# A change to a kernel

A Trainium2 kernel in raw Bass. Each change is traced through the code before it is run; then its result is given, and at the end why.

## The inputs

From the reference program:

~~~python
D_MODEL = 1024
BATCH = 1
SEQ = 1024
DEPTH = 2
GRID_W = 64
CTX_LEN = 256
HEAD_DIM = 64
CONV_W = 256
CONV_GROUPS = 4
CONV_K = 3
RET_HEADS = 6
RET_W = RET_HEADS * HEAD_DIM
NA_HEADS = 6
NA_W = NA_HEADS * HEAD_DIM
MIX_W = CONV_W + RET_W + NA_W
RET_CHUNK = 128
WIN_H = 8
WIN_W = 16
ROPE_BASE = 10000.0
LN_EPS = 1e-5
DEEPNORM_ALPHA = (2 * DEPTH) ** 0.25
DEEPNORM_BETA = (8 * DEPTH) ** -0.25
PROJ_SPLITS = (RET_W, RET_W, NA_W, NA_W,
               RET_W, RET_W, NA_W, NA_W,
               CONV_W, CONV_W, CONV_W, CONV_W)
PROJ_W = sum(PROJ_SPLITS)
KV_W = 2 * RET_W + 2 * NA_W
F32 = jnp.float32
DEPTH_2 = 1
POOL_WINDOWS = (2, 4, 8, 16)
POOL_GROUPS = len(POOL_WINDOWS)
POOL_WIDTH = D_MODEL // 2
POOL_GROUP_DIM = POOL_WIDTH // POOL_GROUPS
RNN_WIDTH = D_MODEL
RNN_HEADS = 16
RNN_HEAD_DIM = RNN_WIDTH // RNN_HEADS
RNN_CONV = 4
LRU_C = 8.0
D_FF = 3 * D_MODEL
FFN_CONV = 3
PLE_DIM = 256
N_BRANCH = 2
RMS_EPS = 1e-6
IN_POOL = POOL_WIDTH
IN_RNN_X = RNN_WIDTH
def setup_inputs(seed=0):
    out = dict(first_inputs(seed))
    for name, value in second_inputs(seed + 1).items():
        if name != "x":
            out[name + "_2"] = value
    return out
def setup_inputs(seed=0):
    import zlib
    import numpy as np
    out = dict(_drawn_inputs(seed))
    spreads = {}
    factors = {'ctx': 3.256,
     'b_mod': 8.0,
     'conv_b': 51.425,
     'na_rpb': 64.0,
     'ln_g': 3.363,
     'b_rg_gates_2': 46.684,
     'ffn_conv_b_2': 5.164,
     'g_ple_gate_2': 22.815,
     'g_ple_post_2': 11.574,
     'ln_b': 7.24,
     'g_mix_pre_2': 3.297,
     'g_mix_post_2': 3.754,
     'pool_scale_2': 4.236,
     'conv_b_2': 2.668,
     'g_ffn_pre_2': 2.691,
     'g_ffn_post_2': 3.88}
    for name, (base, spread) in spreads.items():
        noise = np.random.default_rng([zlib.crc32(name.encode()), seed]).standard_normal(out[name].shape)
        drawn = base * np.exp(spread * noise) if base else spread * noise
        out[name] = __import__('jax').numpy.asarray(drawn.astype(out[name].dtype))
    for name, factor in factors.items():
        out[name] = (out[name] * factor).astype(out[name].dtype)
    return out
~~~

## The kernel

This version passes the check below. Parts that the changes do not touch are left out, as marked.

~~~python
from contextlib import ExitStack
import numpy as np
import concourse.bass as bass
from concourse import mybir
F32 = mybir.dt.float32
F32R = mybir.dt.float32r
ALU = mybir.AluOpType
ACT = mybir.ActivationFunctionType
AX = mybir.AxisListType
P = 128
D = 1024
KD = D // P
SEQ = 1024
CTX = 256
T1 = CTX + SEQ
NT = T1 // P
NC = CTX // P
HD = 64
PAIRS = 3
RET_W = NA_W = 2 * HD * PAIRS
GRID_W, WIN_H, WIN_W = 64, 8, 16
ROWS = SEQ // GRID_W
QT = SEQ // P
# ... lines 24 to 28 left out
ROW_LOC, ROW_CTX = NEAR * BLK_W, CTX // ROWS
# ... lines 30 to 60 left out
HALVES = [(slice(768, T1), [(768, 0, 512)], 5, 7), (slice(0, 768), [(0, 0, 512), (512, 512, 256)], 1, 4)]
MEANS = 6
HEAD_BANK = [0, 3, 1, 3, 1, 3]
LAST = [(slice(CTX, CTX + 512), slice(0, 512)), (slice(CTX + 512, T1), slice(512, SEQ))]
# ... lines 65 to 90 left out
BACK = [1, 0] + list(range(NT - 1, NC, -1))
STATE_AT = [lambda n: n - 1, lambda n: 0 if n == 0 else NT - n]
def o_groups(layer, pair):
    return 3 * (3 * layer + pair)
# ... lines 95 to 104 left out
        self.eng, self.sem, self.n, self.j, self.per, self.m = eng, sem, 0, None, 0, 0
# ... lines 106 to 113 left out
    def link(self, ins):
        self.step(ins)
        self.eng.wait_ge(self.sem, self.count())
# ... lines 117 to 122 left out
def build_kernel(nc, xT, cT, modw, vecs, mats, ropes, rets, bias, s8, s4, s2, rgw, poolw, pooltab, pT, outT):
    V, A, T, G = nc.vector, nc.scalar, nc.tensor, nc.gpsimd
    with ExitStack() as ctx:
        arena = ctx.enter_context(nc.sbuf_tensor("arena", [P, 53208], F32))
        base = 229344 - 53208 * 4
        def at(name, word, shape, dt=F32):
            size = int(np.prod(shape[1:]))
            assert word + size <= 53208, name
            return nc.alloc_sbuf_tensor_at(name, shape, dt, offset=base + 4 * word)
        W_A, W_B, W_C = 0, 2 * KD * T1, 3 * KD * T1
# ... lines 133 to 135 left out
        h_hi = at("h_hi", W_A, [P, KD, T1], F32R)
        h_lo = at("h_lo", W_A + KD * T1, [P, KD, T1], F32R)
        Y = at("Y", W_B, [P, KD, T1])
        QK = at("QK", W_C, [P, 6, T1])
        Vt = at("Vt", W_C + 6 * T1, [P, NT, 3 * P])
        W_CT = W_C + 6 * T1 + NT * 3 * P
# ... lines 142 to 153 left out
        W_YNA = W_B + 5 * T1
        VT = at("VT", W_YNA, [P, 3, T1])
        ST = at("ST", W_YNA, [P, 2, NT, HD])
        SD = [at("SD0", W_YNA + T1, [P, 2, 4 * P]), at("SD1", W_CT + 2 * T1, [P, 2, 4 * P])]
        qw = [at("qw0", W_B + 1536, [P, 2, 4 * P]), at("qw1", W_YNA + T1 + 1024, [P, 2, 4 * P])]
        kw = at("kw", W_CT, [P, 2, NT, P])
        hn_tmp = at("hn_tmp", W_B, [P, 2, T1])
# ... lines 161 to 166 left out
        ev = at("ev", W_C, [P, 4, T1])
        convu = at("convu", W_C + 4 * T1, [P, T1 + 4])
        convo = at("convo", W_C + 5 * T1 + 8, [P, T1 + 2])
        xin = at("xin", W_C, [P, KD, T1])
        stage = at("stage", W_C + 8 * T1, [P, 3, T1])
# ... lines 172 to 200 left out
        raw = [at(f"raw{s}", W_RING + 1024 * s, [P, KD * P]) for s in range(2)]
        bias_slot = [[biasA[:, 0, :], biasA[:, 1, :]], [biasB0[:], raw[0][:]]]
        w_hi = [at(f"w_hi{s}", W_RING + 2048 + 1024 * s, [P, KD * P], F32R) for s in range(2)]
        w_lo = [at(f"w_lo{s}", W_RING + 4096 + 1024 * s, [P, KD * P], F32R) for s in range(2)]
        cm = at("cm", W_SMALL, [P, 3, P])
        vec = at("vec", W_SMALL + 384, [P, NVEC])
        w = W_SMALL + 384 + (NVEC + 7) // 8 * 8
        cact = at("cact", w, [P, 3, KD * 2])
        mod = at("mod", w + 48, [P, 48, 2])
        lg = at("lg", w + 144, [P, 44])
        lru_c = at("lru_c", w + 192, [P, 2, 8])
        wk = at("wk", w + 208, [P, 12])
        gch = at("gch", w + 224, [P, 6])
        st = at("st", w + 232, [P, 2, 8])
        pool_zero = at("pool_zero", w + 248, [P, 8])
# ... lines 216 to 221 stand in the diff
            at_ = 4 * (i % 2) + 2 * (i // 4)
            return modfirst[i % 4 // 2][:, at_:at_ + 2, :]
        def vcol(name, i, n=1):
            o, size = VEC[name]
            assert i + n <= size
            return vec[:, o + i:o + i + n]
        ps = ctx.enter_context(nc.psum_tensor("ps", [P, 8 * 512], F32))
        BANK = 512
        x_saved = nc.dram_tensor("x_saved", [KD, P, T1], F32).ap()
        sems = {}
        def sem(name):
            sems[name] = ctx.enter_context(nc.semaphore(name))
            return sems[name]
        raw_loaded = [sem("raw_loaded0"), sem("raw_loaded1")]
        zero_set = sem("zero_set")
        hi_done, split_done = sem("hi_done"), sem("split_done")
        slab_done, evac_done = sem("slab_done"), sem("evac_done")
        const_in, x_in, mod_in = sem("const_in"), [sem(f"x_in{i}") for i in range(4)], [sem(f"mod_in{i}") for i in range(8)]
        modring_in = [sem("modring_in0"), sem("modring_in1")]
        cact_ready, mod_used = sem("cact_ready"), sem("mod_used")
        mod_clear, mod_copied, mod_turned, mod_added = (sem("mod_clear"), sem("mod_copied"), sem("mod_turned"),
                                                        sem("mod_added"))
        sp_tmp, sp_hi, sp_lo = sem("sp_tmp"), sem("sp_hi"), sem("sp_lo")
        dve_step, act_step = sem("dve_step"), sem("act_step")
        tab_in, rot_ready, rope_done = sem("tab_in"), sem("rot_ready"), sem("rope_done")
        vt_ready, vt_used = sem("vt_ready"), sem("vt_used")
        kt_ready, kt_used = sem("kt_ready"), sem("kt_used")
        lg_ready, dtab, wtab = sem("lg_ready"), sem("dtab"), sem("wtab")
# ... lines 250 to 257 stand in the diff
        rinv_ready, pv_ready, y_used = sem("rinv_ready"), sem("pv_ready"), sem("y_used")
        bias_clear = sem("bias_clear")
        conv_done = sem("conv_done")
        xr_in, xs_out = sem("xr_in"), sem("xs_out")
        xh_in, tail_half, h_free = sem("xh_in"), sem("tail_half"), sem("h_free")
        xa_in, conv_u = sem("xa_in"), sem("conv_u")
        stat_sq, stat_used, std_ready = sem("stat_sq"), sem("stat_used"), sem("std_ready")
        xn_ready, sq_added = sem("xn_ready"), sem("sq_added")
        gate_ready = sem("gate_ready")
        inv_ready, rs_ready, scale_ready = sem("inv_ready"), sem("rs_ready"), sem("scale_ready")
        lx_res, lx_sum, lx_mean, lx_diff = sem("lx_res"), sem("lx_sum"), sem("lx_mean"), sem("lx_diff")
        lx_sq, lx_add, lx_var, lx_std = sem("lx_sq"), sem("lx_add"), sem("lx_var"), sem("lx_std")
        lx_inv, lx_spread, lx_norm = sem("lx_inv"), sem("lx_spread"), sem("lx_norm")
        mx_sq, mx_x, mx_add, mx_sum = sem("mx_sq"), sem("mx_x"), sem("mx_add"), sem("mx_sum")
        mx_std, mx_inv, mx_spread = sem("mx_std"), sem("mx_inv"), sem("mx_spread")
        gelu_done = sem("gelu_done")
# ... lines 274 to 296 left out
        def na_units(l):
            return [(j, t) for j in range(PAIRS) for t in NA_ORDER + list(range(QT, na_tiles(l)))]
        def na_base(l):
            return 0 if l == 0 else PAIRS * na_tiles(0)
# ... lines 301 to 307 left out
        def bias_loads(l, slot):
            return [(m, j, t) for m in range(l + 1) for j in range(PAIRS) for t in (1, 0, QT - 1)
# ... lines 310 to 313 left out
        def load_bias(eng, l, j, t):
            slot = bias_slot_of(j, t)
            for x, nx in BIAS_ROWS:
                k0 = 2 * min(max(x - 2, 0), QT - KEYT) * GRID_W
                b = (PAIRS * l + j) * QT + x
# ... lines 319 to 336 left out
        def _(sp):
            def load(g, s, array, place, k):
                sp.dma_start(raw[s][:, :k * P], array[bass.ds(place, 1)].rearrange("a p n -> p (a n)"))\
# ... lines 340 to 353 left out
            def biases(l):
                units, ub = na_units(l), na_base(l)
                for j in range(PAIRS):
# ... lines 357 to 364 left out
                    if j + 1 < PAIRS:
# ... lines 366 to 383 left out
        def _(pool):
# ... lines 385 to 387 left out
            def split(s, k, g):
                n = k * P
                G.tensor_tensor(w_hi[s][:, :n], raw[s][:, :n], zero.to_broadcast([P, n]), ALU.add).then_inc(hi_done, 1)
                pool.wait_ge(hi_done, g + 1)
                G.tensor_tensor(w_lo[s][:, :n], raw[s][:, :n], w_hi[s][:, :n].bitcast(F32), ALU.subtract)\
                    .then_inc(split_done, 1)
            def weighted_queries(l):
                pool.wait_ge(wtab, l + 1)
                pool.wait_ge(rope_done, 6 * l + 7)
                pool.wait_ge(vt_ready, 6 * l + 3)
                for p in range(PAIRS):
                    q = o_groups(l, p)
                    for i, (n0, cnt) in enumerate(OUT_TILES[l]):
                        if i != 1 and q + i:
                            pool.wait_ge(o_ready, q + (1 if i else 0))
                        qs = QK[:, 3 + p, n0 * P:(n0 + cnt) * P].rearrange("p (t f) -> p t f", f=P)
                        for d in range(2):
                            last = G.tensor_tensor(qw[i % 2][:, d, :cnt * P].rearrange("p (t f) -> p t f", f=P), qs,
                                                   WQ[:, d, p, :].unsqueeze(1).to_broadcast([P, cnt, P]), ALU.mult)
# ... lines 407 to 425 left out
        HN_SEGS = [[(0, 512), (512, 512), (1024, 256)], [(CTX, 512), (CTX + 512, 512)]]
        HN_AT = [[1, 6, 11], [1, 8]]
        @block.tensor
        def _(pe):
            def keep_busy(bank, n):
                for _ in range(n):
                    T.matmul(ps[:, bank * BANK:bank * BANK + 3 * P].rearrange("p (x f) -> p x f", f=P), ones, cm[:],
                             start=True, stop=True)
            def slab(g, s, hi, lo, k_n, segs, slot, ready=None, first=False, between=None, order=None, bank=None, idle=0,
# ... lines 435 to 446 left out
                for x, k in enumerate(order or range(k_n)):
# ... lines 448 to 450 left out
                    for wt, xx, n in ((w_hi, hi, 0), (w_hi, lo, 1), (w_lo, hi, 2)):
                        for t0, c0, size in segs:
                            last = T.matmul(ps[:, o + c0:o + c0 + size], wt[s][:, kk], xx[:, k, t0:t0 + size],
# ... lines 454 to 468 left out
            def first_pair(g, hi, lo, name, idle, lag=3, segs=(SEC, SEC), slot=2, dead=0, freed=None):
                def part(s, k):
                    o = s * slot * BANK
                    for wt, xx, n in ((w_hi, hi, 0), (w_hi, lo, 1), (w_lo, hi, 2)):
                        for t0, c0, size in segs[s]:
                            last = T.matmul(ps[:, o + c0:o + c0 + size], wt[s][:, k * P:(k + 1) * P],
# ... lines 475 to 491 left out
            def modulation(base, chunks):
                for k in range(KD):
                    for m, weights in chunks:
                        q, c = 32 * (m % 4), base + P * (m // 4)
                        last = T.matmul(ps[q:q + 2, c:c + P], cact[:, 2, 2 * k:2 * k + 2],
# ... lines 497 to 499 left out
            def turn_modulation(n, cols):
                pe.wait_ge(mod_copied, n + 4)
                for x, c in enumerate(cols):
                    last = T.transpose(ps[:, c:c + P], mod_row[n][:, x * P:(x + 1) * P], ident)
                last.then_inc(mod_turned, 1)
            pe.wait_ge(mod_clear, 1)
            def first_modulation(q):
# ... lines 507 to 513 left out
                T.transpose(ps[:, 6 * BANK:6 * BANK + P], mod_row[0][:, q * P:(q + 1) * P], ident).then_inc(mod_turned, 1)
            def first_part(s, k):
                for wt, xx, n in ((w_hi, h_hi, 0), (w_hi, h_lo, 1), (w_lo, h_hi, 2)):
                    for t0, c0, size in FULL:
                        o = s * 3 * BANK + c0
                        last = T.matmul(ps[:, o:o + size], wt[s][:, k * P:(k + 1) * P], xx[:, k, t0:t0 + size],
# ... lines 520 to 533 left out
            for l in range(2):
# ... lines 535 to 552 left out
                def turn_values(unit, base):
                    if unit % 3:
                        pe.wait_ge(vt_used, unit)
                    for n in range(NT):
                        last = T.transpose(ps[:, base * BANK + n * P:base * BANK + (n + 1) * P],
                                           VT[:, unit % 3, n * P:(n + 1) * P], ident)
                    last.then_inc(vt_ready, 1)
                def turn_pair_keys(p, gi):
# ... lines 561 to 564 left out
                    else:
# ... lines 566 to 568 left out
                        if gi == 0:
                            pe.wait_ge(sd_ready, o_groups(l, p))
                    for t in range(cnt):
                        b = bank * BANK + t * P
                        last = T.transpose(ps[:, b:b + P], QK[:, p, (n0 + t) * P:(n0 + t + 1) * P], ident)
                    last.then_inc(kt_ready, 1)
                for c in range(6):
                    def beside(k):
# ... lines 577 to 585 left out
                        if c == 5 and k == 6:
                            pe.wait_ge(vt_used, 6 * l + 3)
# ... lines 588 to 590 left out
                    if c == 4:
                        pe.wait_ge(vt_used, 6 * l + 2)
                    slab(g0 + 6 + c, c % 2, h_hi, h_lo, KD, (FULL, part)[c % 2], 3, between=beside)
                pe.wait_ge(evac_done, g0 + 12)
                def own_scores(p, i):
                    n0, cnt = OUT_TILES[l][i]
                    if i:
                        pe.wait_ge(sd_ready, o_groups(l, p) + i)
# ... lines 599 to 602 left out
                    for t in range(cnt):
                        n = n0 + t
                        for a in range(2):
                            r = slice(HD * a, HD * (a + 1))
                            b = (4 + a) * BANK + t * P
                            last = T.matmul(ps[:, b:b + P], QK[r, p, n * P:(n + 1) * P],
                                            QK[r, 3 + p, n * P:(n + 1) * P], start=True, stop=True)
                    last.then_inc(sc_ready, 1)
                def outputs(p, i):
                    n0, cnt = OUT_TILES[l][i]
                    q = o_groups(l, p) + i
                    if q >= 2:
                        pe.wait_ge(o_used, q - 1)
# ... lines 616 to 620 left out
                    for t in range(cnt):
# ... lines 622 to 624 left out
                        for x, d in enumerate(terms):
                            for a in range(2):
                                r = slice(HD * a, HD * (a + 1))
                                T.matmul(ps[r, c:c + P], ST[r, d, STATE_AT[d](n), :], qw[i % 2][r, d, t * P:(t + 1) * P],
                                         start=(t == 0 and x == 0), stop=False, skip_group_check=True)
                    for t in range(cnt):
                        n = n0 + t
                        c = (6 + q % 2) * BANK + t * P
                        for a in range(2):
                            last = T.matmul(ps[HD * a:HD * (a + 1), c:c + P],
                                            Vt[:, n, p * P + HD * a:p * P + HD * (a + 1)],
# ... lines 636 to 638 left out
                for p in range(PAIRS):
# ... lines 640 to 643 left out
                    for d in range(2):
                        for x, n in enumerate(BACK if d else range(NT - 1)):
                            for a in range(2):
                                c = 2 * d * BANK + x * HD
                                last = T.matmul(ps[HD * a:HD * (a + 1), c:c + HD], kw[:, d, n, HD * a:HD * (a + 1)],
                                                Vt[:, n, p * P + HD * a:p * P + HD * (a + 1)], start=True, stop=True,
                                                skip_group_check=True)
                        last.then_inc(u_ready, 1)
                    own_scores(p, 1)
                    outputs(p, 0)
                    own_scores(p, 2)
                    outputs(p, 1)
                    if p < PAIRS - 1:
                        turn_pair_keys(p + 1, 0)
                        turn_pair_keys(p + 1, 1)
                    outputs(p, 2)
                    if p < PAIRS - 1:
                        turn_pair_keys(p + 1, 2)
                hsegs = HN_SEGS[l]
                nu = len(hsegs)
                with pe.Fori(0, PAIRS) as j:
                    for s in range(2):
# ... lines 666 to 675 stand in the diff
                                             start=True, stop=True).then_inc(hn_var, 1)
                        slab(j * 2 + (g0 + G_NA + s), s, h_hi, h_lo, KD, FULL, 3, between=norms)
                def values(k):
                    if k == 2:
                        pe.wait_ge(evac_done, g0 + G_NA + 6)
                    if k in (2, 4, 6):
                        turn_values(6 * l + 3 + (k - 2) // 2, 3)
                slab(g0 + G_NA + 6, 0, h_hi, h_lo, KD, part, 3, between=values)
                pe.wait_ge(vt_used, 6 * l + 6)
                slab(g0 + G_NA + 7, 1, h_hi, h_lo, KD, part, 3)
                with pe.Fori(1, 3) as j:
                    for s in range(2):
                        slab(j * 2 + (g0 + G_NA + 6 + s), s, h_hi, h_lo, KD, part, 3)
                pe.wait_ge(evac_done, g0 + G_NA + 12)
                units, ub = na_units(l), na_base(l)
                def scores(i):
# ... lines 692 to 696 left out
                    heads = [slice(HD * a, HD * (a + 1)) for a in range(2)]
                    q0 = CTX + t * P if t < QT else (t - QT) * P
                    if t < QT:
# ... lines 700 to 704 left out
                        for c, size, k0 in parts:
                            for a, r in enumerate(heads):
                                o = 2 * a * BANK + c
                                last = T.matmul(ps[:, o:o + size], QK[r, 3 + j, q0:q0 + P], QK[r, j, k0:k0 + size],
                                                start=True, stop=True)
                    else:
                        for a, r in enumerate(heads):
                            last = T.matmul(ps[:, 2 * a * BANK:2 * a * BANK + CTX], QK[r, 3 + j, q0:q0 + P],
                                            QK[r, j, :CTX], start=True, stop=True)
                    last.then_inc(s_ready, 1)
                def turn_keys(i):
# ... lines 716 to 718 left out
                    for x, (a, _, p) in enumerate(tiles):
# ... lines 720 to 726 left out
                        last = T.transpose(ps[:, o:o + P], p, ident)
                        if x % 4 == 3 or x == len(tiles) - 1:
                            last.then_inc(pt_ready, 1)
                def apply(i):
# ... lines 731 to 738 left out
                    for x in range(half):
                        for a in range(2):
                            n = tiles[a * half + x][1]
                            T.matmul(ps[HD * a:HD * (a + 1), o:o + P], Vt[:, n, j * P + HD * a:j * P + HD * (a + 1)],
                                     turned_tile(a * half + x), start=(x == 0), stop=(x == half - 1), skip_group_check=True)
                    pe.wait_ge(rinv_ready, ub + i + 1)
                    for a in range(2):
                        last = T.matmul(ps[HD * a:HD * (a + 1), o + P:o + 2 * P],
                                        st[:, i % 2, 6 + a:7 + a].to_broadcast([P, HD]), ident, start=True, stop=True,
# ... lines 748 to 771 left out
                if l == 0:
                    def mean(h):
                        segs = HALVES[h][1]
                        pe.wait_ge(lx_sum, h + 1)
                        for t0, c0, size in segs:
                            last = T.matmul(ps[:, MEANS * BANK + c0:MEANS * BANK + c0 + size], ones, y_sum[:, t0:t0 + size],
                                            start=True, stop=True)
                        last.then_inc(lx_mean, 1)
                    def variance(h):
                        cs, _, bank, _ = HALVES[h]
                        pe.wait_ge(lx_add, 7 * (h + 1))
                        for t in range((cs.stop - cs.start) // P):
                            last = T.matmul(ps[:, bank * BANK + t:bank * BANK + t + 1],
# ... lines 785 to 787 left out
                    def spread(h):
                        cs, _, _, bank = HALVES[h]
                        pe.wait_ge(lx_inv, h + 1)
                        for t in range((cs.stop - cs.start) // P):
                            c = bank * BANK + t * P
                            last = T.transpose(ps[:, c:c + P], rc[:, 1, t:t + 1].to_broadcast([P, P]), ident)
# ... lines 794 to 823 left out
                def last_mean(h):
                    pe.wait_ge(lx_sum, 3 + h)
                    T.matmul(ps[:, MEANS * BANK:(MEANS + 1) * BANK], ones, sum_last[:, LAST[h][1]], start=True, stop=True)\
                        .then_inc(lx_mean, 1)
                def last_columns(h, at_):
                    for t in range(4):
                        c0 = LAST[h][1].start + t * P
                        last = T.matmul(ps[:, VARIANCE * BANK + at_ + t:VARIANCE * BANK + at_ + t + 1], sum_last[:, c0:c0 + P], ones[:, 0:1],
                                        start=True, stop=True, skip_group_check=True)
                    return last
                def last_rows(first, bank):
                    for t in range(4):
                        c = bank * BANK + t * P
                        last = T.transpose(ps[:, c:c + P], rc[:, 1, first + t:first + t + 1].to_broadcast([P, P]), ident)
# ... lines 838 to 871 left out
            def rnn_gate_maps(c, place):
                def maps(k):
# ... lines 874 to 881 left out
                    for m in range(2):
                        for t0, c0, size in SEC:
                            last = T.matmul(ps[:, (4 + 2 * m) * BANK + c0:(4 + 2 * m) * BANK + c0 + size],
# ... lines 885 to 903 left out
            def pool_map(c):
                def maps(k):
# ... lines 906 to 910 left out
                    for t0, c0, size in SEC:
                        last = T.matmul(ps[:, 4 * BANK + c0:4 * BANK + c0 + size], C2[:, 15, c * P:(c + 1) * P],
# ... lines 913 to 922 left out
            def token_means(m, total, bank=4):
                pe.wait_ge(sq_added, m)
                for t in range(SEQ // P):
                    last = T.matmul(ps[:, bank * BANK + t:bank * BANK + t + 1], total[:, t * P:(t + 1) * P], ones[:, 0:1],
                                    start=True, stop=True, skip_group_check=True)
                last.then_inc(stat_used, 1)
            def spread_inverse(n, bank):
                pe.wait_ge(inv_ready, n)
                for t in range(SEQ // P):
                    c = bank * BANK + t * P
                    last = T.matmul(ps[:, c:c + P], rc[:, 1, t:t + 1].to_broadcast([P, P]), ident, start=True, stop=True,
# ... lines 934 to 986 left out
            for t0, c0, size in SEC:
                for k in range(KD):
                    for wt, xx, n in ((w_hi, g_hi, 0), (w_hi, g_lo, 1), (w_lo, g_hi, 2)):
                        last = T.matmul(ps[:, 2 * BANK + c0:2 * BANK + c0 + size], wt[1][:, k * P:(k + 1) * P],
# ... lines 991 to 998 left out
        def xcols(l):
            return slice(0 if l == 0 else CTX, T1)
        @block.scalar
        def _(act):
# ... lines 1003 to 1045 left out
            for l in range(2):
# ... lines 1047 to 1052 left out
                def evac_part(g, dst, func=ACT.Copy, scale=1.0):
                    evac(g, dst[:, skip:], T1 - skip, 3, func, scale)
# ... lines 1055 to 1061 left out
                for c in range(3):
                    for s in range(2):
# ... lines 1064 to 1066 left out
                        if l == 1:
                            if s == 0:
                                evac(g0 + 2 * c, QK[:, c, HALVES[1][0]], 768, 3, scale=HD ** -0.5)
                            else:
                                evac(g0 + 2 * c + 1, QK[:, 3 + c, CTX:768], 512, 3)
# ... lines 1072 to 1075 left out
                        elif s == 0:
                            evac(g0 + 2 * c, QK[:, c, :], T1, 3, scale=HD ** -0.5)
                        else:
                            evac_part(g0 + 2 * c + 1, QK[:, 3 + c, :])
                if l == 0:
                    act.wait_ge(mod_used, MOD_FIRST + 8)
                    A.activation(mod_row[1][:], ps[:, 6 * BANK:6 * BANK + 256], ACT.Copy).then_inc(mod_copied, 1)
                def evac_values(unit, base):
                    act.wait_ge(vt_ready, unit + 1)
                    c = unit % 3
                    A.activation(Vt[:, :, c * P:(c + 1) * P],
                                 ps[:, base * BANK:base * BANK + T1].rearrange("p (t f) -> p t f", f=P), ACT.Copy)\
                        .then_inc(vt_used, 1)
                def partners(c):
                    act.wait_ge(evac_done, g0 + 6)
                    if l == 0 and c == 0:
                        act.wait_ge(mod_added, 5)
                    act.wait_ge(rope_done, 6 * l + c + 1)
                    for q in (32, 0, 96, 64):
                        last = A.activation(ps[q ^ 32:(q ^ 32) + 32, 6 * BANK:8 * BANK], QK[q:q + 32, c, CTX:], ACT.Copy)
                    last.then_inc(rot_ready, 1)
                if l:
# ... lines 1098 to 1108 stand in the diff
                        partners(3)
                    else:
                        partners(5)
                    evac_part(g0 + 7 + 2 * c, Y[:, 2 + c, :], ACT.Silu)
                    if c == 1:
                        partners(4)
                    if c == 0:
                        act.wait_ge(dtab, l + 1)
                        lgl = lg[:, 18 * l:18 * l + 18]
                        A.activation(Dm[:], dtmp[:], ACT.Exp)
                        for d in range(2):
                            for p in range(PAIRS):
                                x = 12 + 3 * d + p
                                A.activation(WQ[:, d, p, :], ret_const[:, 2 + d, :], ACT.Exp, scale=lgl[:, x:x + 1])
                        own.link(A.activation(wk[:], wk[:], ACT.Exp))
                        A.activation(gch[:], lgl[:, 12:18], ACT.Exp, scale=float(P)).then_inc(wtab, 1)
                        partners(1)
                        partners(2)
                for p in range(PAIRS):
                    for i, (n0, cnt) in enumerate(OUT_TILES[l]):
                        act.wait_ge(o_ready, o_groups(l, p) + i + 1)
                        b = (6 + (o_groups(l, p) + i) % 2) * BANK
# ... lines 1131 to 1136 stand in the diff
                        o = s * 3 * BANK
                        A.activation(dst[:, j, :CTX], ps[:, o:o + CTX], ACT.Copy)
                        A.activation(dst[:, j, CTX:].rearrange("p (c r) -> p r c", r=ROWS),
                                     ps[:, o + CTX:o + T1].rearrange("p (r c) -> p r c", r=ROWS), ACT.Copy)\
                            .then_inc(evac_done, 1)
                    for u, (c0, size) in enumerate(HN_SEGS[l]):
# ... lines 1143 to 1155 stand in the diff
                for c in range(3):
                    evac_values(6 * l + 3 + c, 3)
                act.wait_ge(bias_clear, 2 * l + 1)
                load_bias(act, l, 0, 1)
                for c in range(3):
                    act.wait_ge(slab_done, ga + 6 + 2 * c + 1)
                    if l == 0:
                        A.activation(QK[:, 3 + c, :CTX], ps[:, 0:CTX], ACT.Copy, scale=HD ** -0.5)
                    A.activation(by_blocks(QK[:, 3 + c, CTX:]),
                                 ps[:, CTX - skip:T1 - skip].rearrange("p (r b c) -> p r b c", r=ROWS, c=BLK_W), ACT.Copy,
                                 scale=HD ** -0.5).then_inc(evac_done, 1)
                    evac_part(ga + 7 + 2 * c, Y[:, 5 + c, :], ACT.Silu)
                units, ub = na_units(l), na_base(l)
                def exps(i, a):
                    size = NEAR_KEYS if units[i][1] < QT else CTX
# ... lines 1171 to 1174 left out
                def turned(i):
# ... lines 1176 to 1184 left out
                for i in range(len(units)):
                    if i + 1 < len(units):
                        exps(i + 1, 0)
                    turned(i)
# ... lines 1189 to 1202 left out
                def y_high(x):
                    k = order[x]
                    if x < KD - 1:
                        act.wait_ge(h_free, 7 * l + (x if l == 0 else (SEQ * k + SEQ - 1) // T1) + 1)
# ... lines 1207 to 1222 left out
                if l == 0:
# ... lines 1224 to 1266 left out
                    for c in range(HEAD):
                        evac(G_HEAD + c, QK[:, 3 * (c % 2) + c // 2, half], 512, 3, scale=1.0 if c % 2 else HD ** -0.5)
# ... lines 1269 to 1503 left out
        def _(dve):
            own = Chain(dve, dve_step)
            def lows(name, n, src, hi, lo, make=None):
                for k in range(n + 1):
# ... lines 1508 to 1511 left out
                    if k:
                        dve.wait_ge(sp_hi, SPLITS[name] + k)
                        V.tensor_tensor(lo(k - 1), src(k - 1), hi(k - 1).bitcast(F32), ALU.subtract).then_inc(sp_lo, 1)
# ... lines 1515 to 1559 left out
            for l in range(2):
                g0 = LAYER_AT[l]
                lgl = lg[:, 18 * l:18 * l + 18]
                if l == 0:
                    dve.wait_ge(mod_turned, 5)
                    add_modulation(MOD_FIRST, 8, 7 * BANK).then_inc(mod_added, 1)
                    dve.wait_ge(mod_added, 5)
                    own.link(V.tensor_scalar(mod[:, 16:24, :], mod[:, 16:24, :], 1.0 / ALPHA, None, ALU.mult))
                    for x in range(2):
                        own.link(V.tensor_scalar(ln_gain[:, x, :], vcol(f"lng{x}", 0, 8), ALPHA, None, ALU.mult))
                else:
                    dve.wait_ge(xs_out, 16)
                dve.wait_ge(tab_in, 48 * (l + 1))
                for h in range(6):
                    own.link(V.tensor_scalar(dtmp[:, h, :], ret_const[:, 0, :], lgl[:, h:h + 1], None, ALU.mult))
                    own.link(V.scalar_tensor_tensor(dtmp[:, h, :], ret_const[:, 1, :], lgl[:, 6 + h:7 + h], dtmp[:, h, :],
# ... lines 1576 to 1588 stand in the diff
                    for gi, (n0, cnt) in enumerate(GROUPS):
                        u = 9 * l + 3 * p + gi
                        dve.wait_ge(kt_ready, u + 1)
                        if gi == 0 and p:
                            dve.wait_ge(u_ready, 2 * (3 * l + p))
                        b = (4 + (3 * p + gi) % 2 if p else gi) * BANK
                        for d in range(2):
                            w = wk[:, 6 * d + 2 * p:6 * d + 2 * p + 2].unsqueeze(1).unsqueeze(3)
                            last = V.tensor_tensor(kw[:, d, n0:n0 + cnt, :].rearrange("p t (a f) -> p t a f", a=2),
                                                   ps[:, b:b + cnt * P].rearrange("p (t a f) -> p t a f", a=2, f=HD),
                                                   w.to_broadcast([P, cnt, 2, HD]), ALU.mult)
                        last.then_inc(kt_used, 1)
                    q = o_groups(l, p)
                    def decayed(i):
                        cnt = OUT_TILES[l][i][1]
                        if i != 1 and q + i:
                            dve.wait_ge(o_ready, q + (1 if i else 0))
                        dve.wait_ge(sc_ready, q + i + 1)
                        for a in range(2):
                            b = (4 + a) * BANK
                            last = V.tensor_tensor(SD[i % 2][:, a, :cnt * P].rearrange("p (t f) -> p t f", f=P),
                                                   ps[:, b:b + cnt * P].rearrange("p (t f) -> p t f", f=P),
                                                   Dm[:, 2 * p + a, :].unsqueeze(1).to_broadcast([P, cnt, P]), ALU.mult)
# ... lines 1612 to 1616 left out
                    for x in range(NT - 1):
                        for d in range(2):
                            c = 2 * d * BANK + x * HD
                            if x == 0:
                                ins = V.tensor_copy(ST[:, d, 0, :], ps[:, c:c + HD])
                            else:
                                ins = V.scalar_tensor_tensor(ST[:, d, x, :], ST[:, d, x - 1, :], gch[:, 3 * d + p:3 * d + p + 1],
                                                             ps[:, c:c + HD], ALU.mult, ALU.add)
                            if x == NT - 2 and d == 1:
                                ins.then_inc(state_ready, 1)
                            else:
                                own.step(ins)
                        if x < NT - 2:
                            dve.wait_ge(dve_step, own.n)
                    decayed(1)
                    decayed(2)
                nu = len(HN_SEGS[l])
                with dve.Fori(0, PAIRS) as j:
                    own.enter(j, 2 * nu)
                    for u, (c0, size) in enumerate(HN_SEGS[l]):
# ... lines 1637 to 1644 stand in the diff
                        V.tensor_tensor(y, y, o, ALU.mult).then_inc(hn_done, 1)
                own.leave(PAIRS)
                V.memset(biasA[:], MASKED).then_inc(bias_clear, 1)
                V.memset(biasB0[:], MASKED)
                dve.wait_ge(split_done, g0 + G_CONV + 1)
                V.memset(raw[0][:], MASKED).then_inc(bias_clear, 1)
                units, ub = na_units(l), na_base(l)
                def zeros(j, t, a):
                    return bias_slot[bias_slot_of(j, t)][a].rearrange("p (r c) -> p r c", c=GRID_W)[:, :, ROW_LOC:ROW]
                def maxima(i):
                    j, t = units[i]
                    if t in (0, 1, QT - 1):
                        dve.wait_ge(bias_in[bias_slot_of(j, t)], bias_count(l, j, t))
                        V.memset(zeros(j, t, 0), 0.0)
                        own.link(V.memset(zeros(j, t, 1), 0.0))
                    dve.wait_ge(s_ready, ub + i + 1)
                    m = st[:, i % 2, :]
                    for a in range(2):
# ... lines 1663 to 1667 left out
                        if t < QT:
                            c0 = ROW_LOC if t == QT - 1 else 0
                            b = bias_slot[bias_slot_of(j, t)][a].rearrange("p (r c) -> p c r", c=GRID_W)[:, c0:c0 + ROW, :]
# ... lines 1671 to 1677 left out
                def sums(i):
# ... lines 1679 to 1682 left out
                def turned(i):
# ... lines 1684 to 1701 left out
                for i in range(len(units)):
                    if i + 1 < len(units):
                        maxima(i + 1)
                    sums(i)
                    turned(i)
# ... lines 1707 to 1709 left out
                if l == 0:
                    dve.wait_ge(y_used, PAIRS * na_tiles(0))
# ... lines 1712 to 1715 left out
                def y_low(h, x):
                    k = order[x]
                    dve.wait_ge(sp_hi, SPLITS[("y0a", "y0b")[h] if l == 0 else "y1"] + x + 1)
                    if l == 0:
                        V.tensor_tensor(h_lo[:, k, halves[h]], Y[:, k, halves[h]], h_hi[:, k, halves[h]].bitcast(F32),
                                        ALU.subtract).then_inc(sp_lo, 1)
                    else:
                        V.tensor_tensor(g_lo[:, k, :], Y[:, k, CTX:], g_hi[:, k, :].bitcast(F32), ALU.subtract)\
                            .then_inc(sp_lo, 1)
                for c in range(2):
                    ge = g0 + G_CONV + 4 * c
                    dve.wait_ge(evac_done, ge + 2)
                    if c == 0:
# ... lines 1729 to 1731 left out
                        V.memset(convu[:, T1 + 3:T1 + 4], 0.0)
                    if l == 0:
                        V.tensor_tensor(convu[:, 1:CTX + 1], ev[:, 0, :CTX], ev[:, 1, :CTX], ALU.mult)
                    own.link(V.tensor_tensor(convu[:, CTX + 3:T1 + 3], ev[:, 0, CTX:], ev[:, 1, CTX:], ALU.mult))
# ... lines 1736 to 1739 left out
                    n = T1 + 2 - o
# ... lines 1741 to 1755 left out
                if l == 0:
                    def residual(h, n):
# ... lines 1758 to 1761 left out
                        for c0, c1, part in ((0, CTX, 1), (CTX, 768, 0)) if h else ((cs.start, cs.stop, 0),):
                            ins = V.scalar_tensor_tensor(Y[:, n, c0:c1], ps[:, o + c0:o + c1], mod[:, 16 + n, part:part + 1],
                                                         xin[:, n, c0:c1], ALU.mult, ALU.add)
# ... lines 1765 to 1772 left out
                    def centred(h):
# ... lines 1774 to 1781 left out
                        for k in range(KD):
                            V.tensor_tensor(Y[:, k, cs], Y[:, k, cs],
                                            ps[:, MEANS * BANK:MEANS * BANK + cs.stop - cs.start],
                                            ALU.subtract).then_inc(lx_diff, 1)
# ... lines 1786 to 1794 left out
                    def next_low(h, k):
                        cs = halves[h]
                        dve.wait_ge(sp_hi, SPLITS[("h1a", "h1b")[h]] + k + 1)
                        V.tensor_tensor(h_lo[:, k, cs], xin[:, k, cs], h_hi[:, k, cs].bitcast(F32), ALU.subtract)\
# ... lines 1799 to 1816 left out
                    for n in range(KD):
# ... lines 1818 to 1822 left out
                        if n == 3:
# ... lines 1824 to 1827 left out
                            wide = [x.unsqueeze(2).to_broadcast([P, 8, 2]) for x in (ln_gain[:, 0, :], vcol("lnb0", 0, 8))]
# ... lines 1829 to 1864 left out
                def centred(h, behind):
# ... lines 1866 to 1874 left out
                    for k in range(KD):
                        V.tensor_tensor(Y[:, k, full], Y[:, k, full], ps[:, MEANS * BANK:(MEANS + 1) * BANK], ALU.subtract)\
# ... lines 1877 to 1907 left out
                def mixed(h, behind):
# ... lines 1909 to 1912 left out
                    for k in range(KD + 1):
# ... lines 1914 to 1919 left out
                        if k:
                            dve.wait_ge(sp_hi, SPLITS[name] + k)
                            V.tensor_tensor(g_lo[:, k - 1, cut], product(k - 1), g_hi[:, k - 1, cut].bitcast(F32),
                                            ALU.subtract).then_inc(sp_lo, 1)
# ... lines 1924 to 1983 left out
            def low(c):
                dve.wait_ge(sp_hi, SPLITS["rnn"] + c + 1)
                V.tensor_tensor(r_lo[:, c, :], B2[:, 6, :], r_hi[:, c, :].bitcast(F32), ALU.subtract).then_inc(sp_lo, 1)
# ... lines 1987 to 2004 left out
            for c in range(4):
# ... lines 2006 to 2016 left out
                V.tensor_tensor(C2[:, 12, :16], C2[:, 12, :16], pu[:, 16:32], ALU.subtract)
                V.scalar_tensor_tensor(C2[:, 12, 16:], s[:, 32:], 1.0 / (2 << c), pu[:, 32:], ALU.mult, ALU.subtract)\
                    .then_inc(pool_d, 1)
                if c:
                    dve.wait_ge(sp_hi, SPLITS["pool"] + c)
                    V.tensor_tensor(r_lo[:, c - 1, :], C2[:, 13, :], r_hi[:, c - 1, :].bitcast(F32), ALU.subtract)\
                        .then_inc(sp_lo, 1)
            dve.wait_ge(sp_hi, SPLITS["pool"] + 4)
            V.tensor_tensor(r_lo[:, 3, :], C2[:, 13, :], r_hi[:, 3, :].bitcast(F32), ALU.subtract).then_inc(sp_lo, 1)
            def merged_low(k):
                dve.wait_ge(sp_hi, SPLITS["merged"] + k + 1)
                V.tensor_tensor(g_lo[:, k, :], B2[:, k, :], g_hi[:, k, :].bitcast(F32), ALU.subtract).then_inc(sp_lo, 1)
# ... lines 2029 to 2045 left out
            for k in range(KD + 1):
# ... lines 2047 to 2050 left out
                if k:
                    dve.wait_ge(sp_hi, SPLITS["h3"] + k)
                    V.scalar_tensor_tensor(g_lo[:, k - 1, :], B2[:, k - 1, :], vcol("g_ffn_pre", k - 1),
                                           g_hi[:, k - 1, :].bitcast(F32), ALU.mult, ALU.subtract).then_inc(sp_lo, 1)
# ... lines 2055 to 2059 left out
            for f in range(FF_GROUPS):
                gf = G_FFN + 24 * f
                for c in range(FF_CHUNKS):
# ... lines 2063 to 2080 left out
                    V.tensor_tensor(r_lo[:, c, :], fft[:], r_hi[:, c, :].bitcast(F32), ALU.subtract).then_inc(sp_lo, 1)
# ... lines 2082 to 2093 left out
            for k in range(KD + 1):
# ... lines 2095 to 2098 left out
                if k:
                    dve.wait_ge(sp_hi, SPLITS["h4"] + k)
                    V.scalar_tensor_tensor(g_lo[:, k - 1, :], B2[:, k - 1, :], vcol("g_ple_gate", k - 1),
                                           g_hi[:, k - 1, :].bitcast(F32), ALU.mult, ALU.subtract).then_inc(sp_lo, 1)
# ... lines 2103 to 2121 left out
            for n in range(KD):
                own.link(V.scalar_tensor_tensor(C2[:, n, :], C2[:, n, :], vcol("g_ple_post", n), side_scaled,
                                                ALU.mult, ALU.mult))
                for t0, c0, size in SEC if n == KD - 1 else [(0, 0, SEQ)]:
# ... lines 2126 to 2133 left out
                elif n == 6:
                    for t0, c0, size in SEC:
                        dve.wait_ge(tail_half, t0 // 512 + 1)
                        V.tensor_tensor(gates[1][:, t0:t0 + size], ps[:, 2 * BANK + c0:2 * BANK + c0 + size],
# ... lines 2138 to 2141 left out
def partners_apart(w):
    lane = np.arange(HD).reshape(2, 2, HD // 4).transpose(1, 0, 2).reshape(HD)
    order = (np.arange(0, RET_W, HD)[:, None] + lane[None, :]).reshape(RET_W)
# ... lines 2145 to 2148 left out
def features(v):
    v = v.reshape(-1, P)
    return v.T
def constants():
# ... lines 2153 to 2155 left out
    blk = np.kron(np.eye(2, dtype=f), np.full((HD, HD), 1.0 / HD, f))
    mats = np.stack([ident, ones, blk], 1)
# ... lines 2158 to 2162 left out
    nf = HD // 4
# ... lines 2164 to 2167 left out
    ropes = np.stack([np.cos(ang), np.where((d % HD < 32)[:, None], f(-1), f(1)) * np.sin(ang)]).astype(f)
# ... lines 2169 to 2175 left out
def bias_layout(rpb):
# ... lines 2177 to 2179 left out
    out = np.empty((L, PAIRS, QT, P, 2, LOC), np.float32)
    for t in range(QT):
# ... lines 2182 to 2191 left out
        out[:, :, t] = part.reshape(L, PAIRS, 2, P, LOC).transpose(0, 1, 3, 2, 4)
    return out.reshape(L * PAIRS * QT, P, 2, LOC)
def kernel(**inputs):
# ... lines 2195 to 2199 left out
    xT = xall.T.reshape(KD, P, T1)
# ... lines 2201 to 2203 left out
    bm = a["b_mod"].reshape(48, P).T
    vals["bmod"] = np.stack([bm, bm], 2).reshape(P, 96)
    for l in range(2):
# ... lines 2207 to 2212 left out
        two = np.repeat(dl.reshape(2, PAIRS, 2), HD, axis=2).reshape(2 * PAIRS, P).T
# ... lines 2214 to 2247 left out
    wg = a["w_rg_gates_2"][0].reshape(2, 8, 2, HD, HD)
    rgw = np.zeros((2, 8, P, P), np.float32)
    rgw[:, :, :HD, :HD] = wg[:, :, 0]
    rgw[:, :, HD:, HD:] = wg[:, :, 1]
    pT = a["p_2"][0, 0].T.reshape(2, P, SEQ)
# ... lines 2253 to 2265 left out
    return np.ascontiguousarray(out.reshape(D, SEQ).T)[None]
~~~

## The check

Each version is built for the chip and then run in the instruction-level simulator with its race detector on. The run must end, and the outputs must be finite and agree with the reference within bounds. A version can fail by a data race, a semaphore race, a deadlock, NaN or inf, wrong values, a read of memory that it has not written, or a refusal by the build. The simulator fills memory that was never written with NaN and refuses most reads of bytes that still belong to an earlier tile.

## Change 1, to the kernel above

~~~diff
--- before.py
+++ after.py
@@ -216,6 +216,7 @@
         rc = at("rc", w + 288, [P, 2, 8])
         ln_gain = at("ln_gain", w + 304, [P, 2, 8])
         mod_ln = at("mod_ln", w + 256, [P, 16, 2])
+        value_sums = at("value_sums", w + 256, [P, 2 * NT])
         lgt = at("lgt", W_CT + 2 * SEQ + 512, [P, 6, 44])
         ident, ones, blk = cm[:, 0, :], cm[:, 1, :], cm[:, 2, :]
         def first_pair_of_chunks(i):
@@ -250,8 +251,7 @@
         u_ready, state_ready = sem("u_ready"), sem("state_ready")
         qw_ready = sem("qw_ready")
         sc_ready, sd_ready, o_ready, o_used = sem("sc_ready"), sem("sd_ready"), sem("o_ready"), sem("o_used")
-        hn_mean, hn_diff, hn_sq, hn_var, hn_std, hn_done = (sem("hn_mean"), sem("hn_diff"), sem("hn_sq"),
-                                                            sem("hn_var"), sem("hn_std"), sem("hn_done"))
+        hn_sq, hn_var, hn_std, hn_done = sem("hn_sq"), sem("hn_var"), sem("hn_std"), sem("hn_done")
         bias_in = [sem("bias_in0"), sem("bias_in1")]
         s_ready, nm_ready = sem("s_ready"), sem("nm_ready")
         p_ready, pt_ready, pt_dve, pt_act = sem("p_ready"), sem("pt_ready"), sem("pt_dve"), sem("pt_act")
@@ -666,10 +666,6 @@
                         def norms(k):
                             for u, (c0, size) in enumerate(hsegs):
                                 c = j * nu + (9 * l + u)
-                                if 8 * s + k == HN_AT[l][u]:
-                                    pe.wait_ge(o_used, o_groups(l, PAIRS))
-                                    T.matmul(ps[:, 6 * BANK:6 * BANK + size], blk, QK[:, bass.ds(j + 3, 1), c0:c0 + size],
-                                             start=True, stop=True).then_inc(hn_mean, 1)
                                 if 8 * s + k == HN_AT[l][u] + 3:
                                     pe.wait_ge(hn_sq, c + 1)
                                     T.matmul(ps[:, 7 * BANK:7 * BANK + size], blk, hn_tmp[:, 0, c0:c0 + size],
@@ -1098,11 +1094,6 @@
                     act.wait_ge(xs_out, 16)
                 for c in range(3):
                     evac(g0 + 6 + 2 * c, VT[:, c, :], T1, 3)
-                    if c == 1:
-                        evac_values(6 * l, 0)
-                        evac_values(6 * l + 1, 0)
-                    if c == 2:
-                        evac_values(6 * l + 2, 0)
                     if c == 0:
                         partners(0)
                     elif c == 1:
@@ -1131,6 +1122,7 @@
                         A.activation(QK[:, 3 + p, n0 * P:(n0 + cnt) * P], ps[:, b:b + cnt * P], ACT.Copy).then_inc(o_used, 1)
                 ga = g0 + G_NA
                 nu = len(HN_SEGS[l])
+                act.wait_ge(o_used, o_groups(l, PAIRS))
                 for j in range(PAIRS):
                     def taken(s, dst):
                         act.wait_ge(slab_done, j * 2 + (ga + s + 1))
@@ -1143,13 +1135,14 @@
                         c = j * nu + (9 * l + u)
                         if HN_AT[l][u] == 8:
                             taken(0, QK)
-                        act.wait_ge(hn_diff, c + 1)
                         A.activation(hn_tmp[:, 0, c0:c0 + size],
                                      QK[:, bass.ds(j + 3, 1), c0:c0 + size].rearrange("p a n -> p (a n)"), ACT.Square)\
                             .then_inc(hn_sq, 1)
                         if HN_AT[l][u] == 6:
                             taken(0, QK)
                         act.wait_ge(hn_var, c + 1)
+                        if j:
+                            act.wait_ge(hn_done, c + 1 - nu)
                         A.activation(hn_tmp[:, 1, c0:c0 + size], ps[:, 7 * BANK:7 * BANK + size], ACT.Sqrt,
                                      bias=vcol("eps", 0)).then_inc(hn_std, 1)
                     taken(1, VT)
@@ -1576,13 +1569,24 @@
                                                     ALU.mult, ALU.add))
                 V.tensor_scalar(wk[:, 0:6], lgl[:, 0:6], vcol("cols", 0), None, ALU.mult)
                 V.tensor_scalar(wk[:, 6:12], lgl[:, 6:12], vcol("cols", 1), None, ALU.mult).then_inc(dtab, 1)
+                def centred_values(c):
+                    dve.wait_ge(vt_ready, 6 * l + c + 1)
+                    turned = ps[:, 0:T1].rearrange("p (t a f) -> p t a f", a=2, f=HD)
+                    sums = value_sums[:].rearrange("p (t a) -> p t a", a=2)
+                    own.link(V.tensor_reduce(sums, turned, AX.X, ALU.add))
+                    V.scalar_tensor_tensor(Vt[:, :, c * P:(c + 1) * P].rearrange("p t (a f) -> p t a f", a=2),
+                                           sums.unsqueeze(3).to_broadcast([P, NT, 2, HD]), -1.0 / HD, turned, ALU.mult,
+                                           ALU.add).then_inc(vt_used, 1)
                 for c in range(6):
+                    if c in (3, 4):
+                        centred_values(c - 3)
                     x = QK[:, c, CTX:]
                     dve.wait_ge(rot_ready, 6 * l + c + 1)
                     dve.wait_ge(rope_done, 6 * l + c + 1)
                     own.link(V.tensor_tensor(rope_tmp[:], ps[:, 6 * BANK:8 * BANK], sinT[:], ALU.mult))
                     own.link(V.tensor_tensor(x, x, cosT[:], ALU.mult))
                     V.tensor_tensor(x, x, rope_tmp[:], ALU.add).then_inc(rope_done, 1)
+                centred_values(2)
                 dve.wait_ge(rope_done, 6 * l + 7)
                 dve.wait_ge(wtab, l + 1)
                 for p in range(PAIRS):
@@ -1637,8 +1641,6 @@
                         c = j * nu + (9 * l + u)
                         o = QK[:, bass.ds(j + 3, 1), c0:c0 + size].rearrange("p a n -> p (a n)")
                         y = Y[:, bass.ds(j + 2, 1), c0:c0 + size].rearrange("p a n -> p (a n)")
-                        dve.wait_ge(hn_mean, c + 1)
-                        V.tensor_tensor(o, o, ps[:, 6 * BANK:6 * BANK + size], ALU.subtract).then_inc(hn_diff, 1)
                         dve.wait_ge(hn_std, c + 1)
                         own.link(V.reciprocal(hn_tmp[:, 1, c0:c0 + size], hn_tmp[:, 1, c0:c0 + size]))
                         own.link(V.tensor_tensor(o, o, hn_tmp[:, 1, c0:c0 + size], ALU.mult))
~~~

### Trace

1. The diff, hunk by hunk.
 - `value_sums` [P, 20] is placed at `w + 256`, the first word of `mod_ln` (32 words).
 - Semaphores `hn_mean` and `hn_diff` go.
 - PE `norms`: the mean matmul into bank 6 and its `o_used` wait go.
 - ACT: three `evac_values(6*l + c, 0)` calls go.
 - ACT: one `o_used` wait is added before the head norm loop.
 - ACT: the `hn_diff` wait goes, and a `hn_done` wait precedes Sqrt for j > 0.
 - DVE: `centred_values(c)` reads banks 0 to 2, writes `value_sums` and `Vt`, and increments `vt_used`. It stands before ropes 3 and 4 and after rope 5.
 - DVE: the mean subtraction goes.

2. Arithmetic. Each output is built from `Vt` directly (SD against Vt) or from ST, which sums kw against Vt. Both are linear in Vt, and each head uses its own 64 columns `p * P + HD * a`. Subtracting from each token's 64 values their mean makes the head mean of the output zero, up to rounding. `centred_values` forms `sums * (-1/HD) + turned`, with t, a, f matching `Vt[:, :, c*P:(c+1)*P]`. The variance matmul with `blk` still works on centred data. The NA values (units 3 to 5) keep `evac_values`, uncentred, as they should.

3. Are the new operands legal? `tensor_reduce` reads PSUM [P,10,2,64] and writes fp32 SBUF [P,10,2]. The second instruction has one PSUM tensor, `turned`, and one SBUF tensor, `sums`, so the rule of the Trainium skill's "PSUM — Partial Sum Buffer" page, at most one PSUM tensor input on VectorE, holds. All start at partition 0. Does the three-dimensional free shape fit an instruction that also has an immediate? As patterns, the output is (384,10),(1,128), the sums are (1,20),(0,64), and the PSUM view is one run of 1280. Each reduces to at most two dims. The Trainium skill does not state this instruction's limit, so a small doubt stays, without a printed line that fails.

4. Deadlock, l = 0. ACT in c=0: evac VT0, partners(0), evac Y2, then partners(1), partners(2). DVE can therefore do ropes 0 to 2 with no value turn. `centred_values(0)` waits `vt_ready` 1. The old ACT code took units 0 and 1 just after evac of VT1 and before evac of Y3, so those turns needed nothing beyond VT1's evacuation; the lines that call them in `beside` are left out.
 PE's turn of unit 1 waits `vt_used` 1, which DVE gives after rope 2. ACT now goes evac VT1, partners(3) (waits `rope_done` 4, meaning rope 2 done under the existing offset), evac Y3, partners(4).
 Rope 3 needs partners(3), which needs no turn. `centred_values(1)` then gives `vt_used` 2, the value PE awaits before slab c=4. Does slab c=3 need it to finish? Its unit 1 turn needs only count 1. So no cycle forms.
 Last trip: PE runs slab c=4, ACT evacuates VT2, partners(5) waits rope 4, which follows `centred_values(1)` and partners(4). Rope 5 completes, `centred_values(2)` waits `vt_ready` 3 from the turn in c=5, and gives `vt_used` 3, awaited at `c == 5 and k == 6`. Rope 5 does not need slab 5 complete. Closed.

5. Does `vt_used` now have two incrementers that race? DVE makes 6l+1 to 6l+3, ACT makes 6l+4 to 6l+6. PE passes `pe.wait_ge(vt_used, 6 * l + 3)` before it can turn unit 6l+3, and ACT waits that turn's `vt_ready`. In the other direction PE passes `vt_used` 6l+6 before the next layer's turns, which DVE awaits. Every value has one possible origin.

6. PSUM banks. DVE reads words 0 to 1279, banks 0 to 2. PE overwrites them only behind `vt_used` (next turn, slab c=4, or the k == 6 wait). ACT meanwhile reads banks 3 to 5 for Y3 or writes 6 and 7 for partners. ACT's evac of VT2 from bank 0 follows slab c=4, which follows `vt_used` 6l+2. No shared bank.

7. `value_sums` against `mod_ln`. The first layer's sums are used before the `n == 3` code whose `wide` operands point to building the norm and modulation product. The exact `mod_ln` lines are left out. If it makes the second layer's h, `next_low` on DVE waits `sp_hi` for every chunk, and layer 1's `vt_ready` needs slabs over that h. Then ACT's reads precede the overwrite. A use of `mod_ln` after layer 1's values is not shown. Within one call, reduce is followed by `own.link`, so the sum is complete before it is read. Between calls stand rope links on DVE, which order the earlier sum read before the next reduce.

8. `Vt` lifetime. PE's readers follow `vt_used` 6l+3 and `kt_used`, both DVE increments after the last Vt write. In layer 1, `vt_ready` places the write after PE's NA reads of layer 0.

9. The removed `o_used` wait. Which accesses leaned on it? Bank 7 receives the variance matmul, while outputs alternate in banks 6 and 7. PE now waits `hn_sq`, and the Square follows ACT's `act.wait_ge(o_used, o_groups(l, PAIRS))`: 9 for l=0, 18 for l=1, with nine increments per layer. So the last output copy has landed before Square reads QK and before PE writes bank 7. ACT's earlier increments do not depend on this wait, so it cannot block itself.

10. `hn_tmp`. Half 0: Square of (j,u) overwrites what PE read for (j-1,u); ACT had awaited that `hn_var`. Half 1: Sqrt overwrites the reciprocal that DVE reads. Formerly `hn_diff` on the same DVE queue ordered this. Now `hn_done >= c + 1 - nu`: l=0, j=1, u=0 gives c=3, wait 1, exactly (0,0); j=2, u=2 gives c=8, wait 6, exactly (1,2); l=1, j=1, u=0 gives c=11, nu=2, wait 10, after nine of layer 0. Right. For j=0 the half overlaps qw0, whose PE reads precede the final `o_ready`.

11. DVE's in-place write of o follows `hn_std`, which follows `hn_var` and so `hn_sq`, so Square has read it. RAW on o is covered by `o_used` before Square. The loop still makes two links per u, agreeing with `own.enter(j, 2 * nu)`; the removed subtraction was not a link. PE at 8s+k = 4, 9, 14 waits Squares that ACT can issue: u=1's Square precedes `taken(0)`, and u=2's PE point lies in s=1. The `hn_done` waits only point to j-1. No cycle.

12. No fault was found. The riskiest new access is Sqrt's write to `hn_tmp[:, 1]`, closed by `act.wait_ge(hn_done, c + 1 - nu)`. Remaining doubts are the instruction's pattern limit and the unseen uses of `mod_ln`. The forecast is a pass.

Verdict before the run: it passes the check (chance of passing: 82 in 100).

### Result

The version passed the check.

## Why change 1 passed

A near version failed with a data race:

~~~text
RaceCondition: Single-core race (core 0)
WRITE(hn_tmp_75) without proper synchronization with prior op READ(hn_tmp_75) which is DVE instruction #199, but this WRITE is only synchronized with DVE instructions through #197.
Prior Instruction I-16485 : DVE TensorTensor out=[dt.float32@QK_52_set:R[DVE_tmp_16492][[7680, 128], [1, 512]]] in=[dt.float32@QK_52_set:R[DVE_tmp_16492][[7680, 128], [1, 512]], dt.float32@hn_tmp_75_set+1280:[[2560, 128], [1, 512]]] op=AluOpType.mult  update:S[dve_step]++1
[cut]
~~~

From that version to this one:

~~~diff
--- before.py
+++ after.py
@@ -1142,4 +1142,6 @@
                             taken(0, QK)
                         act.wait_ge(hn_var, c + 1)
+                        if j:
+                            act.wait_ge(hn_done, c + 1 - nu)
                         A.activation(hn_tmp[:, 1, c0:c0 + size], ps[:, 7 * BANK:7 * BANK + size], ACT.Sqrt,
                                      bias=vcol("eps", 0)).then_inc(hn_std, 1)
~~~

The weak place is the upper half of `hn_tmp`. DVE's `own.link(V.tensor_tensor(o, o, hn_tmp[:, 1, c0:c0 + size], ALU.mult))` reads it, and ACT's Sqrt for the next `j` overwrites it. Before the change ACT waited for `hn_diff`, incremented by a DVE subtraction that came after the earlier `j`'s linked multiply; that ordered the overwrite as a side effect. The change removes the subtraction and both waits, and `hn_var` orders nothing about this read.

The added `act.wait_ge(hn_done, c + 1 - nu)` replaces it: `hn_done` is incremented by the product that DVE issues after the link on that multiply.

The near version differs only by this wait. Its message names the prior read, DVE #199, a multiply from `hn_tmp` at +1280 with 512 elements, against a write synchronised only through #197. That is layer 0's `u=0` segment; layer 1's first would start at +1536. The writer's line is cut; it is likely the Sqrt of the following `j`, which needs `hn_done` 1 when `j=1`. The rule, that an overwrite must be ordered after the other engine's read, comes from the message; the order itself comes from the code.

The trace in hindsight. The forecast was right. Step 10 decided it: it saw that removing `hn_diff` removed the order on the upper half and closed it with the new wait. Recounted, c=3 waits for 1, c=8 for 6 and c=11 for 10, as stated. The near run confirms that the hazard is real without the wait.



Step 4 rested partly on the left-out lines of `beside`, and step 7 on the left-out uses of `mod_ln`. The pass settles both for the checked run, and the build's acceptance settles step 3's pattern doubt. Nothing here was run on a chip.

To carry over. When an instruction and its semaphore are removed from a loop, list every buffer reuse that its wait ordered as a side effect, and check that a remaining or new wait orders each overwrite after the previous trip's last read on the other engine.
